# A change to a kernel

A Trainium2 kernel in Tile. Each change is traced through the code before it is run; then its result is given, and at the end why.

## The inputs

From the reference program:

~~~python
D_MODEL = 1024
BATCH = 1
SEQ = 256
DEPTH = 2
N_MIXERS = 2
HEAD_DIM = 128
GDN_HEADS = D_MODEL // HEAD_DIM
GDN_CONV = 4
GDN_CHUNK = 64
NSA_Q_HEADS = D_MODEL // HEAD_DIM
NSA_KV_HEADS = NSA_Q_HEADS // 4
CMP_LEN = 32
CMP_STRIDE = 16
SLC_BLOCK = 64
SLC_TOPK = 16
WINDOW = 512
NSA_Q_BLOCK = 64
MEM_TOKENS = 256
MEM_HEADS = 4
NUM_BUCKETS = 32
MAX_DISTANCE = 128
D_FF = ((8 * D_MODEL // 3 + 255) // 256) * 256
FFN_CONV = 3
MEM_WIDTH = MEM_HEADS * HEAD_DIM
MIX_WIDTH = D_MODEL + MEM_WIDTH
GDN_COLS = 4 * GDN_HEADS * HEAD_DIM + 2 * GDN_HEADS
NSA_KV_WIDTH = NSA_KV_HEADS * HEAD_DIM
NSA_COLS = NSA_Q_HEADS * HEAD_DIM + 6 * NSA_KV_WIDTH + 3 * NSA_Q_HEADS
N_GDN = (DEPTH + 1) // 2
N_NSA = DEPTH // 2
EPS = 1e-6
GRID_W = 64
CTX_LEN = 256
HEAD_DIM_2 = 64
ATTN_WIDTH = D_MODEL // 2
N_Q_HEADS = ATTN_WIDTH // HEAD_DIM_2
N_KV_HEADS = 2
Q_GROUP = N_Q_HEADS // N_KV_HEADS
KV_WIDTH = N_KV_HEADS * HEAD_DIM_2
ATTN_SCALE = HEAD_DIM_2 ** -0.5
Q_BLOCK = 128
N_MOD = 9
def setup_inputs(seed=0):
    out = dict(first_inputs(seed))
    for name, value in second_inputs(seed + 1).items():
        if name != "x":
            out[name + "_2"] = value
    return out
def setup_inputs(seed=0):
    import zlib
    import numpy as np
    out = dict(_drawn_inputs(seed))
    spreads = {}
    factors = {'norm_mix_w': 3.047,
     'norm_ffn_w': 2.767,
     'mem_norm_w': 8.0,
     'gdn_norm_w': 4.857,
     'nsa_cmp_pos_k': 8.0,
     'nsa_cmp_pos_v': 10.825,
     'ffn_conv_b': 4.04,
     'ctx_2': 5.216,
     'b_mod_2': 3.765,
     'qk_norm_g_2': 8.0,
     'pool_scale_2': 5.241,
     'v_norm_g_2': 5.536,
     'b_sp_2': 5.444,
     'rel_bias': 2.908}
    for name, (base, spread) in spreads.items():
        noise = np.random.default_rng([zlib.crc32(name.encode()), seed]).standard_normal(out[name].shape)
        drawn = base * np.exp(spread * noise) if base else spread * noise
        out[name] = __import__('jax').numpy.asarray(drawn.astype(out[name].dtype))
    for name, factor in factors.items():
        out[name] = (out[name] * factor).astype(out[name].dtype)
    return out
~~~

## The kernel

This version passes the check below. Parts that the changes do not touch are left out, as marked.

~~~python
import math
from contextlib import ExitStack, nullcontext
from itertools import chain
import numpy as np
import concourse.bass as bass
import concourse.tile as tile
from concourse import mybir
from concourse._compat import with_exitstack
F32 = mybir.dt.float32
F32R = mybir.dt.float32r
BF16 = mybir.dt.bfloat16
AF = mybir.ActivationFunctionType
OP = mybir.AluOpType
AX = mybir.AxisListType
P = 128
D = 1024
S = 256
KD = D // P
DFF = 2816
NFC = DFF // 256
EPS = 1e-6
NEG = -1.0e30
C_ID, C_TRIU, C_FLIP, C_MASK, C_ROPE, C_POOL = 0, 128, 256, 384, 544, 800
C_END = C_POOL + 2048
# ... lines 25 to 40 left out
    ss = np.stack([-si, si], 2).reshape(S, 64)
# ... lines 42 to 58 left out
def bc(ap, dim, n):
    return ap.unsqueeze(dim).to_broadcast([*ap.shape[:dim], n, *ap.shape[dim:]])
def view(ap, shape):
    names = "abcd"[:len(shape)]
    return ap.rearrange(f"p ({' '.join(names)}) -> p {' '.join(names)}", **dict(zip(names[1:], shape[1:])))
def interleave(gens, width):
    gens, live = list(gens), []
    while gens or live:
        while gens and len(live) < width:
            live.append(gens.pop(0))
        for g in list(live):
            if next(g, live) is live:
                live.remove(g)
def play(gens):
    for g in gens:
        next(g, None)
def pipeline(items, first, second, ahead):
    done = []
    for i in range(len(items) + ahead):
        if i < len(items):
            done.append(first(*items[i]))
        if i >= ahead:
            second(*items[i - ahead], done[i - ahead])
class Cols:
    def __init__(self, hi, lo):
        self.hi, self.lo = hi, lo
        self.rest = []
    def finish(self):
        while self.rest:
            self.rest.pop(0)()
    def k(self, k, sl=slice(None)):
        if sl.start != 0:
            self.finish()
        return self.hi[k // 4][:, k % 4, sl], self.lo[k // 4][:, k % 4, sl]
class Ahead:
    def __init__(self, load):
        self.load, self.w = load, None
    def start(self):
        if self.w is None:
            self.w = self.load()
        return self.w
class Net:
    def __init__(self, ctx, tc, a, out):
        self.ctx, self.tc, self.nc, self.a, self.out = ctx, tc, tc.nc, a, out
        pool = lambda name, **k: ctx.enter_context(tc.tile_pool(name=name, **k))
        self.cst = pool("cst", bufs=1)
        self.wp = pool("wp", bufs=3)
        self.pg = pool("pg", bufs=20)
        self.scp = pool("scp", bufs=8)
        self.sm = pool("sm", bufs=4)
        self.mp = pool("mp", bufs=2)
        self.ps = pool("ps", bufs=8, space=bass.MemoryType.PSUM)
        self.dr = pool("dr", bufs=1, space=bass.MemoryType.DRAM)
        self.n = 0
        self.fill = None
        self.hold = None
    def page(self, name, shape=(1024,), dt=F32):
        self.n += 1
        t = self.pg.tile([P, 1024], dt, tag="pg", name=f"{name}{self.n}")
        n = int(np.prod(shape))
        return t[:, :n] if len(shape) == 1 else view(t[:, :n], shape)
    def sc(self, dt=F32):
        self.n += 1
        return self.scp.tile([P, 512], dt, tag="sc", name=f"sc{self.n}")
    def small(self, tag, n, bufs=None):
        self.n += 1
        return self.sm.tile([P, n], F32, tag=tag, name=f"{tag}{self.n}", bufs=bufs)
    def bank(self, tag="ps"):
        self.n += 1
        return self.ps.tile([P, 512], F32, tag=tag, bufs=7 if tag == "ps" else 1, name=f"{tag}{self.n}")
    def cols(self, name):
        mk = lambda s: [self.page(name + s, (4, S), F32R) for _ in range(2)]
        return Cols(mk("h"), mk("l"))
    def first_constants(self):
        nc = self.nc
        self.c3 = self.cst.tile([P, 384], F32, name="c3")
# ... lines 135 to 138 left out
        self.pick = self.cst.tile([P, 34], F32, name="pick")
        nc.vector.memset(self.pick, 0.0)
        nc.vector.memset(self.pick[:, 1::2], 1.0)
        self.mhalf = self.cst.tile([P, 16], F32, name="mhalf")
        nc.vector.memset(self.mhalf, -0.5)
        self.phalf = self.cst.tile([P, 4], F32, name="phalf")
        nc.vector.memset(self.phalf, 0.5)
        self.vec = self.cst.tile([P, 512], F32, name="vec")
        self.vcol = {}
        self.vectors([("norm_mix_w", 16)], 3 * P + 88)
    def vectors(self, group, c0):
# ... lines 150 to 152 left out
        for name, n in group:
            if name[-1] in "01" and name.startswith("ffn_conv"):
                src = a[name[:-1]][int(name[-1])]
            else:
                src = a[name]
            nc.sync.dma_start(t[r:r + n], src.flatten().rearrange("(r c) -> r c", c=P))
# ... lines 159 to 163 left out
    def constants(self):
        nc = self.nc
        nc.sync.dma_start(self.c3[:, 128:384], self.a["cst"][:, 128:384])
        self.eye4 = self.cst.tile([P, 32], F32, name="eye4")
        nc.vector.tensor_reduce(self.eye4, self.ident.rearrange("p (j b) -> p b j", j=4), axis=AX.X, op=OP.add)
        self.ones = self.cst.tile([P, 4], F32, name="ones")
# ... lines 170 to 178 left out
    def v(self, name, o, n):
        c = self.vcol[name] + o
        return self.vec[:, c:c + n]
    def bcast(self, vec, out):
        self.nc.sync.dma_start(out, vec.unsqueeze(0).to_broadcast([P, vec.shape[0]]))
        return out
    def w(self, src, shape, pages=False):
        self.n += 1
        kk, n = shape
        raw = self.wp.tile([P, 2048], F32, tag="raw", name=f"raw{self.n}")[:, :kk * n]
        rv = view(raw, shape)
        srcs = src if isinstance(src, list) else [src]
        q = P // len(srcs)
        for i, x in enumerate(srcs):
# ... lines 193 to 195 left out
        else:
            hi, lo = (self.wp.tile([P, 2048], F32R, tag=f"w{x}", name=f"w{x}{self.n}")[:, :kk * n] for x in "hl")
            hi, lo = ([x[:, i * kk * n // 2:(i + 1) * kk * n // 2] for i in range(2)] for x in (hi, lo))
        m = kk * n // 2
        for i in range(2):
            rh = raw[:, i * m:(i + 1) * m]
            with self.held():
                self.nc.scalar.activation(hi[i], rh, AF.Copy)
            for j in range(2):
# ... lines 205 to 208 left out
    def wk(self, w, k, sl=slice(None)):
        return w[k][0][:, sl], w[k][1][:, sl]
    def split(self, hi, lo, src):
        self.nc.scalar.activation(hi, src, AF.Copy)
        self.nc.vector.tensor_tensor(lo, src, hi.bitcast(F32), op=OP.subtract)
    def held(self):
        return nullcontext() if self.hold is None else self.tc.issue_after(self.hold)
    def mm(self, *a, **k):
        self.last = self.nc.tensor.matmul(*a, **k).ins
    def tr(self, *a, **k):
        self.last = self.nc.tensor.transpose(*a, **k).ins
    def step(self, n=1):
        if self.fill is not None:
            with self.tc.issue_after(self.last):
                for _ in range(n):
                    next(self.fill, None)
    def steps(self):
        while True:
            self.step()
            yield
    def mm3(self, out, l, r, start, stop):
        mm = self.mm
        mm(out, l[0], r[0], start=start, stop=False)
        mm(out, l[0], r[1], start=False, stop=False)
        mm(out, l[1], r[0], start=False, stop=stop)
    def rstd(self, ss, n, scale, tag):
        r = self.small(tag, n)
        self.nc.vector.tensor_scalar(r, ss, scale, EPS, op0=OP.mult, op1=OP.add)
        self.nc.gpsimd.tensor_tensor(r, r, self.mhalf[:, :n], op=OP.pow)
        return r
    def sumsq(self, x):
        ss = self.small("ss", 2)
        for c in range(2):
            self.nc.scalar.activation(self.sc(BF16), x[:, c * 512:(c + 1) * 512], AF.Square, scale=1.0 / 32,
                                      accum_out=ss[:, c:c + 1])
        return ss
    def sumsq4(self, x, out):
        junk = self.sc()
        for i in range(4):
            self.nc.scalar.activation(junk[:, i * P:(i + 1) * P], x[:, i * P:(i + 1) * P], AF.Square,
                                      accum_out=out[:, i:i + 1])
    def row_rstd(self, ss):
        r = self.small("rr", 1)
        self.nc.vector.tensor_scalar(r, ss[:, 0:1], ss[:, 1:2], EPS, op0=OP.add, op1=OP.add)
        self.nc.gpsimd.tensor_tensor(r, r, self.mhalf[:, :1], op=OP.pow)
        return r
    def norm_t(self, x, t, outs, ss=None, later=False):
        nc = self.nc
        r = self.row_rstd(self.sumsq(x) if ss is None else ss)
        tok = slice(t * P, (t + 1) * P)
        xn = [self.sc() for _ in range(2)]
        nc.vector.tensor_scalar(xn[0], x[:, :512], r, None, op0=OP.mult)
        nc.scalar.activation(xn[1], x[:, 512:], AF.Copy, scale=r)
        if later:
            outs[0][2].rest.append(lambda: self.norm_cols(xn, tok, outs))
        else:
            self.norm_cols(xn, tok, outs)
    def norm_cols(self, xn, tok, outs):
        nc = self.nc
        for b in range(2):
            ps = view(self.transpose4([xn[b][:, k * P:(k + 1) * P] for k in range(4)]), (4, P))
            for gain, shift, o in outs:
                tmp = view(self.sc(), (4, P))
                for i in range(4):
                    k = 4 * b + i
                    g, f = gain[:, k:k + 1], 0.0 if shift is None else shift[:, k:k + 1]
                    if b == 0:
                        nc.vector.tensor_scalar(tmp[:, i], ps[:, i], g, f, op0=OP.mult, op1=OP.add)
                    else:
                        nc.scalar.activation(tmp[:, i], ps[:, i], AF.Identity, scale=g, bias=f)
                    if i % 2:
                        j = slice(i - 1, i + 1)
                        self.split(o.hi[b][:, j, tok], o.lo[b][:, j, tok], tmp[:, j])
    def transpose4(self, ins):
        ps = self.bank()
        for i, x in enumerate(ins):
            r, c = x.shape
            self.tr(ps[:c, i * P:i * P + r], x, self.ident[:r, :r])
        return ps
    def wcols(self, src, c0, n, pages=False):
        return self.w(src[:, c0:c0 + n].rearrange("(k p) c -> p k c", p=P), [KD, n], pages)
    def ws(self, w, h, f, out):
        sl = slice(f * P, (f + 1) * P)
        for k in range(KD):
            self.mm3(out, self.wk(w, k, sl), h.k(k), k == 0, k == KD - 1)
    def xs(self, w, h, t, out):
        sl = slice(t * P, (t + 1) * P)
        for k in range(KD):
            self.mm3(out, h.k(k, sl), w[k], k == 0, k == KD - 1)
    def feature_steps(self, src, c0, n, h, consume):
        for g in range(n // 256):
            w = self.wcols(src, c0 + g * 256, 256)
            ps = self.bank()
            for f in range(2):
                self.ws(w, h, f, ps[:, f * S:(f + 1) * S])
                if f:
                    consume(2 * g, ps)
                yield
    def feature_rows(self, *args):
        for _ in self.feature_steps(*args):
            pass
    def w512(self, src, c0, pages=False):
        return [self.w(src[q * 512:(q + 1) * 512, c0:c0 + 512].rearrange("(k p) c -> p k c", p=P), [4, 512], pages)
                for q in range(2)]
    def token_steps(self, src, c0, h, consume, w=None, halves=False):
        w = self.w512(src, c0) if w is None else w
        for t in range(2):
            ps = self.bank()
            for k in range(KD):
                self.mm3(ps, h.k(k, slice(t * P, (t + 1) * P)), w[k // 4][k % 4], k == 0, k == KD - 1)
                if halves and k == 3:
                    yield
            consume(t, ps)
            yield
    def token_rows(self, *args):
        for _ in self.token_steps(*args):
            pass
# ... lines 326 to 347 left out
    def down(self, *args, **kwargs):
        for _ in self.down_steps(*args, **kwargs):
            pass
    def down_steps(self, nk, wsrc, lhs, done, streams=1, ahead=None, between={}, steps=()):
        acc = {}
        pend = []
        def half(i, w, hs, t, s, c):
            h = hs[s][t]
            for k in range(2):
                cs = slice(c * 512, (c + 1) * 512)
                self.mm3(acc[s, t][c], (h[0][:, k], h[1][:, k]), self.wk(w, k, cs),
                         i == 0 and k == 0, i == nk - 1 and k == 1)
        def run(i, w, hs, t):
            for s in range(streams):
                if i == 0:
                    acc[s, t] = [self.bank("fill" if s and t and c else "ps") for c in range(2)]
                for c in range(2):
                    half(i, w, hs, t, s, c)
                    yield
        for i in range(nk):
            w = self.w(wsrc(i), [2, D], i == nk - 1)
            hs = [lhs(s, i) for s in range(streams)]
            yield from run(i, w, hs, 0)
            if i in steps:
                self.step()
            pend.append((i, w, hs))
            if i in between:
                between[i]()
            if 0 < i < nk - 2:
                yield from run(*pend.pop(0), 1)
            if ahead is not None and i == nk - 3:
                ahead.start()
        done(0, 0, acc[0, 0])
        for s in range(streams):
            for c in range(2):
                for p in pend:
                    half(*p, 1, s, c)
                    yield
            if s == 0:
                done(0, 1, acc[0, 1])
        self.late = [lambda s=s, t=t: done(s, t, acc[s, t]) for s in range(1, streams) for t in range(2)]
    def rows2(self, i, wsrc):
        return wsrc[i * 256:(i + 1) * 256].rearrange("(k p) c -> p k c", p=P)
    def ffn_ahead(self, w_up):
        return Ahead(lambda: [self.wcols(w_up, DFF + g * 256, 256, True) for g in range(2)])
    def ffn(self, hs, w_up, w_down, done, conv=None, first=None, ahead=None, between={}, middle=None, steps=()):
        nc = self.nc
        n = len(hs)
        pages = [self.page("hid") for _ in range((n * NFC + 1) // 2)]
        hid = [[pages[(s * NFC + g) // 2][:, (s * NFC + g) % 2 * 512:][:, :512] for g in range(NFC)] for s in range(n)]
        early, turns = {}, []
        if n == 1:
            w = first.start()
            vb = [self.bank() for _ in range(2)]
            for t in range(2):
# ... lines 403 to 405 left out
                if not t:
                    self.step()
                    hs[0].finish()
                    self.step()
                else:
                    turns.pop(0)()
                row = self.sc()
                nc.scalar.activation(row, ps, AF.Copy)
                def turn(t=t, row=row):
                    for g in range(2):
                        for f in range(2):
                            self.tr(vb[g][:, f * S + t * P:f * S + (t + 1) * P],
                                    row[:, (2 * g + f) * P:(2 * g + f + 1) * P], self.ident)
                turns.append(turn)
            early = {0: vb[0], 1: vb[1]}
        for g in range(NFC):
            if g in between:
                with self.tc.issue_after(self.last):
                    between[g]()
            gates, vals, w = [None] * n, [None] * n, [None] * 2
            order = [(half, s) for half in range(2) for s in reversed(range(n))]
            if g == 0:
                order.sort(key=lambda x: -x[1])
            for half, s in order:
                if half and g in early:
                    vals[0] = early[g]
                    continue
                if w[half] is None:
                    w[half] = self.wcols(w_up, half * DFF + g * 256, 256)
                ps = self.bank()
                for f in range(2):
                    self.ws(w[half], hs[s], f, ps[:, f * S:(f + 1) * S])
                    if turns:
                        turns.pop(0)()
                    if g in steps:
                        self.step()
                if half:
                    vals[s] = ps
                    continue
                y = gates[s] = self.sc()
                if conv is None:
                    nc.scalar.activation(y, ps, AF.Silu)
                    continue
                cw, cb = conv
                for f in range(2):
                    tap = lambda j: self.v(cw, j * 22 + 2 * g + f, 1)
                    p_, y_ = ps[:, f * S:(f + 1) * S], y[:, f * S:(f + 1) * S]
                    nc.scalar.activation(y_, p_, AF.Identity, scale=tap(2), bias=self.v(cb, 2 * g + f, 1))
                    for j in (1, 0):
                        d = 2 - j
                        nc.vector.scalar_tensor_tensor(y_[:, d:], p_[:, :S - d], tap(j), y_[:, d:],
                                                       op0=OP.mult, op1=OP.add)
                nc.scalar.activation(y, y, AF.Silu)
            for s in range(n):
                nc.vector.tensor_tensor(hid[s][g], vals[s], gates[s], op=OP.mult)
        def lhs(s, i):
            hi, lo = self.sc(F32R), self.sc(F32R)
            self.split(hi, lo, hid[s][i])
            hi, lo = view(hi, (2, S)), view(lo, (2, S))
            return [(hi[:, :, t * P:(t + 1) * P], lo[:, :, t * P:(t + 1) * P]) for t in range(2)]
        if middle is not None:
            middle()
        self.down(NFC, lambda i: self.rows2(i, w_down), lhs, done, n, ahead)
    def mem_norm(self, layer):
        h = self.cols("mem")
        for t in range(2):
            m = self.page("m")
            self.nc.sync.dma_start(m, self.a["mem"][0, t * P:(t + 1) * P])
            self.norm_t(m, t, [(self.v("mem_norm_w", layer * 8, 8), None, h)], None, True)
        return h
    def mem_kv(self, layer, h):
        nc = self.nc
        km, vm = self.page("km", (4, S)), self.page("vm", (2, 512))
        src = self.a["mem_w_kv"][layer]
        keys = self.feature_steps(src, 0, 512, h,
                                  lambda f0, ps: nc.scalar.activation(km[:, f0:f0 + 2], view(ps, (2, S)), AF.Copy))
        def steps():
            yield from keys
            yield from self.token_steps(src, 512, h, lambda t, ps: nc.scalar.activation(vm[:, t], ps, AF.Copy))
        return (km, vm), steps()
    def mem_attend(self, qm, kv):
        nc = self.nc
# ... lines 488 to 507 left out
    def softmax(self, s):
        nc = self.nc
        _, a, n = s.shape
        mx, sm = self.small("mx", 8), self.small("smx", 8)
        nc.vector.tensor_reduce(mx[:, :a], s, axis=AX.X, op=OP.max, negate=True)
        p = view(self.sc(), (a, n))
        for i in range(a):
            nc.scalar.activation(p[:, i], s[:, i], AF.Exp, bias=mx[:, i:i + 1], accum_out=sm[:, i:i + 1])
        nc.vector.reciprocal(sm[:, :a], sm[:, :a])
        for i in range(a):
            nc.vector.tensor_scalar(p[:, i], p[:, i], sm[:, i:i + 1], None, op0=OP.mult)
        return p
    def gdn(self, h, first):
# ... lines 521 to 524 left out
        G = 4
# ... lines 526 to 529 left out
        def zgate(c, w=None, halves=False):
            z.append(self.page("z", (2, 512)))
            return self.token_steps(src, 3 * D + c * 512, h, lambda t, ps: nc.scalar.activation(
                z[c][:, t], ps, AF.Silu), w, halves)
# ... lines 534 to 559 left out
        def decays():
            ps = self.bank()
            mm(ps[:, 0:16], self.triu, g, start=True, stop=True)
            mm(ps[:, 16:32], self.ones[:, 0:1].to_broadcast([P, P]), g, start=True, stop=True)
            nc.vector.tensor_copy(gc, ps[:, 0:16])
            tt(kd, ps[:, 16:32], gc, op=OP.subtract)
            nc.scalar.activation(kd, kd, AF.Exp)
            nc.scalar.activation(egc, gc, AF.Exp)
            ts(negc, egc, -1.0, None, op0=OP.mult)
        def conv_steps(j, nm):
            dst = [self.page(nm, (8, P)) for _ in range(2)]
            def conv(f0, ps):
                y = self.sc()
                for f in range(2):
                    tap = lambda i: self.v("gdn_conv_w", i * 24 + j * 8 + f0 + f, 1)
                    p_, y_ = ps[:, f * S:(f + 1) * S], y[:, f * S:(f + 1) * S]
                    nc.scalar.activation(y_, p_, AF.Copy, scale=tap(3))
                    for i in (2, 1, 0):
                        d = 3 - i
                        stt(y_[:, d:], p_[:, :S - d], tap(i), y_[:, d:], op0=OP.mult, op1=OP.add)
                for n in range(2):
                    nc.scalar.activation(dst[n][:, f0:f0 + 2], view(y, (2, S))[:, :, n * P:(n + 1) * P], AF.Silu)
# ... lines 582 to 584 left out
        LT, AT = {}, {}
# ... lines 586 to 623 left out
        def levels():
            two = [self.mp.tile([P, 2048], F32, tag="mraw", name=f"lev{i}") for i in range(2)]
            T, L, V = (two[0][:, i * 512:(i + 1) * 512] for i in range(3))
# ... lines 627 to 629 left out
            Q = [slice(32 * b, 32 * b + 32) for b in range(4)]
# ... lines 631 to 635 left out
            def masked(lev):
                m = ms[:, lev % 2]
                tt(heads(m), heads(L), bc(mask[:, lev * 32:(lev + 1) * 32], 1, 16), op=OP.mult)
                return m
# ... lines 640 to 731 left out
        KD_, NKV, U = flat(kT[0]), [flat(x) for x in vT], LT
# ... lines 733 to 799 left out
    def nsa_load(self):
        nc, a = self.nc, self.a
        tab, hot = self.rows = self.page("tab"), self.page("hot")
        nc.vector.memset(tab[0:33, 0:8], NEG)
        nc.sync.dma_start(tab[0:32, 0:8], a["rel_bias"])
        nc.sync.dma_start(hot[:33, :512], a["onehot"])
    def nsa_bias(self):
# ... lines 807 to 812 left out
        scratch = self.dr.tile([8, 512], F32, name="rev")
        nc.sync.dma_start(scratch, hot[:8, 512:])
        self.rows = []
# ... lines 816 to 820 left out
    def nsa_flip(self, i):
        o = self.page("bias")
        for j in range(2):
            sl = slice(j * 512, (j + 1) * 512)
            ps = self.bank()
            self.mm(ps, self.flip, self.rows[i][:, sl], start=True, stop=True)
            self.nc.scalar.activation(o[:, sl], ps, AF.Copy)
        self.bias.append(view(o, (8, P)))
    def compress(self, kc, pos, w1, w2, feature_major, o):
# ... lines 830 to 839 left out
        for hf in range(2):
            self.n += 1
            raw = view(self.wp.tile([P, 2048], F32, tag="raw", name=f"raw{self.n}")[:, :2048], (16, P))
# ... lines 843 to 854 left out
        hid = self.sc()[:, :30]
# ... lines 856 to 865 left out
    def nsa_ahead(self):
        return Ahead(lambda: [self.wcols(self.a["nsa_w_in"][0], c0, 256, True) for c0 in (1792, 2304)])
    def nsa(self, h, first):
# ... lines 869 to 900 left out
        gates, qm = self.tail_rows(src, 2560, 24, h)
        gates = gates.rearrange("p t c -> p (t c)")
        nc.scalar.activation(gates, gates, AF.Exp, scale=-1.0)
        ts(gates, gates, 1.0, None, op0=OP.add)
        nc.vector.reciprocal(gates, gates)
        gates = view(gates, (2, 8, 3))
        bias = self.bias
        qT = [self.page("q", (4, S)) for _ in range(2)]
        def queries(g):
            return self.feature_steps(src, g * 512, 512, h, lambda f0, ps: nc.scalar.activation(
                qT[g][:, f0:f0 + 2], two(ps), AF.Copy, scale=P ** -0.5))
        mix = [None, None]
        def unit(t, g):
# ... lines 914 to 973 left out
            for j in range(2):
                for k in range(t + 1):
# ... lines 976 to 978 left out
                    if first:
                        po = self.bank()
                    mm(po, *pend, start=first, stop=False)
                    pend, first = (vt[:, j, k, g * P:(g + 1) * P], pt), False
                    yield
            mm(po, *pend, start=False, stop=True)
            self.split(mix[t][0][:, hs], mix[t][1][:, hs], view(po, (4, P)))
        for _ in queries(0):
# ... lines 987 to 991 left out
        return mix, mo, {i: lambda x=x: play(x) for i, x in enumerate(
            [[C, m2, m3, C], [m2, m3, C, E], [m3, E], [E, E, E, E, E]])}
    def mixed(self, layer, mix, mo, done, ahead, between={}):
        order = (4, 5, 0, 1, 2, 3)
        def lhs(s, i):
            i = order[i]
            if i < 4:
                return [(m[0][:, 2 * i:2 * i + 2], m[1][:, 2 * i:2 * i + 2]) for m in mix]
            j = 2 * i - 8
            return [(m[:, 0, j:j + 2], m[:, 1, j:j + 2]) for m in mo]
        self.down(6, lambda i: self.rows2(order[i], self.a["w_out"][layer]), lhs, done, 1, ahead, between)
    def residual(self, rows, then, gates=None, scale=1.0):
        nc = self.nc
        def done(s, t, banks):
            ss = self.small("ss", 2)
            for c in range(2):
                cs = slice(c * 512, (c + 1) * 512)
                x = rows[s][t][:, cs]
                if gates is None:
                    nc.vector.tensor_tensor(x, x, banks[c], op=OP.add)
                else:
                    tmp = self.sc()
                    nc.vector.tensor_tensor(tmp, banks[c], gates[s][:, cs], op=OP.mult)
                    nc.vector.scalar_tensor_tensor(x, tmp, scale, x, op0=OP.mult, op1=OP.add)
                nc.scalar.activation(self.sc(BF16), x, AF.Square, scale=1.0 / 32, accum_out=ss[:, c:c + 1])
            then(s, t, ss)
        return done
    def norm_after(self, x, mods, gates=None, scale=1.0):
        out = []
        def then(s, t, ss):
            if not out:
                out.append(self.cols("h"))
            self.norm_t(x[t], t, [(*mods(), out[0])], ss, t == 1)
        return out, self.residual([x], then, gates, scale)
    def block1(self):
        nc, a = self.nc, self.a
        self.x = [self.cst.tile([P, D], F32, name=f"x{t}") for t in range(2)]
        x = self.x
        load = lambda t: nc.sync.dma_start(x[t], a["x"][0, t * P:(t + 1) * P])
        load(0)
        self.first_constants()
        first = Ahead(lambda: self.w512(a["gdn_w_in"][0], 3 * D))
        first.start()
        load(1)
        h = self.cols("h")
        for t in range(2):
            self.norm_t(x[t], t, [(self.v("norm_mix_w", 0, 8), None, h)], None, t == 1)
        def norm_to(name, o):
            return self.norm_after(x, lambda: (self.v(name, o, 8), None))
        mix, mo, rest = self.gdn(h, first)
        self.fill = self.mod_rows(0, range(1))
        f0, f1 = (self.ffn_ahead(a["ffn_w_up"][i]) for i in range(2))
        h, done = norm_to("norm_ffn_w", 0)
        self.mixed(0, mix, mo, done, f0, rest)
        h2, done = norm_to("norm_mix_w", 8)
        n0 = self.nsa_ahead()
        self.ffn(h, a["ffn_w_up"][0], a["ffn_w_down"][0], done, ("ffn_conv_w0", "ffn_conv_b0"), f0, n0,
                 {0: self.nsa_load, 3: self.nsa_bias, **{6 + i: lambda i=i: self.nsa_flip(i) for i in range(3)}})
        mix, mo, rest = self.nsa(h2[0], n0)
        h, done = norm_to("norm_ffn_w", 8)
        self.mixed(1, mix, mo, done, f1, rest)
        fin = self.bcast(a["final_norm_w"], self.page("fin"))
        out = []
        def final(s, t, ss):
            r = self.row_rstd(ss)
            nc.vector.scalar_tensor_tensor(x[t], x[t], r, fin, op0=OP.mult, op1=OP.mult)
            if not out:
                out.append(self.cols("h"))
            self.norm_t(x[t], t, [(*self.mods(0, 0, 0), out[0])], None, t == 1)
        self.ffn(h, a["ffn_w_up"][1], a["ffn_w_down"][1], self.residual([x], final), ("ffn_conv_w1", "ffn_conv_b1"), f1, None,
                 {0: self.ctx_load, 2: lambda: self.ctx_rows(0), 4: lambda: self.hc.finish(), 5: lambda: self.ctx_rows(1),
                  7: lambda: self.hc.finish()})
        self.h = out[0]
        self.fill = chain(self.mod_sums(0, range(2, 9)), self.mod_sums(1, range(2)))
    def mod_init(self):
        nc = self.nc
        self.cc = self.cst.tile([P, KD, 32], F32, name="cc")
        cv = self.cc.rearrange("p k (r j) -> p k r j", j=2)
        for j, n in enumerate(("c_2", "c_ctx_2")):
            nc.scalar.activation(cv[:, :, :, j], bc(self.v(n, 0, 8), 2, 16), AF.Silu)
        self.modd = [self.dr.tile([2, 9 * D], F32, name=f"mod{i}") for i in range(2)]
        self.modc = [self.cst.tile([P, 2 - i, 72], F32, name=f"modc{i}") for i in range(2)]
    def mod_rows(self, layer, groups):
        nc, a = self.nc, self.a
        w = a["w_mod_2"][layer]
        blocks = [(g, 4 if g < 4 else 2, k0) for g in groups for k0 in range(0, KD, 1 if g < 4 else 2)]
        raws = []
        def load():
            g, nb, k0 = blocks[len(raws)]
            self.n += 1
            kk = 4 // nb
            raws.append(view(self.mp.tile([P, 2048], F32, tag="mraw", name=f"mraw{self.n}"), (kk, nb * 512)))
            nc.sync.dma_start(raws[-1], w[k0 * P:(k0 + kk) * P, g * 2048:g * 2048 + nb * 512].rearrange(
                "(k p) c -> p k c", p=P))
        load()
        for n, (g, nb, k0) in enumerate(blocks):
            if n + 1 < len(blocks):
                load()
            if k0 == 0:
                ps = self.bank("fill")
            kk = 4 // nb
            for k in range(kk):
# ... lines 1094 to 1096 left out
            if k0 + kk == KD:
                yield from self.mod_out(layer, ps, range(2 * g, 2 * g + nb // 2), 512)
            else:
                yield
    def mod_sums(self, layer, js):
# ... lines 1102 to 1105 left out
        def load():
            j, k0 = blocks[len(raws)]
            self.n += 1
            raws.append(view(self.mp.tile([P, 2048], F32, tag="mraw", name=f"mraw{self.n}"), (2, D)))
            nc.sync.dma_start(raws[-1], w[k0 * P:(k0 + 2) * P, j * D:(j + 1) * D].rearrange("(k p) c -> p k c", p=P))
        load()
        for n, (j, k0) in enumerate(blocks):
            if n + 1 < len(blocks):
                load()
            if k0 == 0:
                self.n += 1
                sums = [self.page("sum")]
                if layer == 0 and j < 5:
                    sums.append(self.mp.tile([P, D], F32, tag="sum", bufs=1, name=f"sum{self.n}"))
            for k in range(2):
                for i, x in enumerate(sums):
                    c = self.cc[:, k0 + k, i:i + 1]
                    if k0 + k == 0:
                        nc.vector.tensor_scalar(x, raws[n][:, k], c, None, op0=OP.mult)
                    else:
                        nc.vector.scalar_tensor_tensor(x, raws[n][:, k], c, x, op0=OP.mult, op1=OP.add)
                if k or len(sums) > 1:
                    yield
            if k0 + 2 < KD:
                continue
            ps = self.bank("fill")
            for i, x in enumerate(sums):
                for b in range(4):
                    self.mm(ps[32 * b:32 * b + 32, :256], self.pick[:, 1 - i:33 - i],
                            x[:, b * 256:(b + 1) * 256], start=i == 0, stop=i == len(sums) - 1,
                            tile_position=(0, 32 * b))
            yield from self.mod_out(layer, ps, (j,), 256)
    def mod_out(self, layer, ps, js, n):
        nc = self.nc
        bm = self.a["b_mod_2"][layer]
# ... lines 1141 to 1143 left out
        m = self.mp.tile([P, 512], F32, tag="mb", name=f"mb{self.n}")[:np_, :n]
# ... lines 1145 to 1149 left out
        yield
        ps = self.bank("fill")
        for i in range(ni):
            self.tr(ps[:, i * P:i * P + np_], m[:, i * P:(i + 1) * P], self.ident[:np_, :np_])
# ... lines 1154 to 1161 left out
        yield
    def mods(self, layer, j, c=0):
        o = self.modc[layer][:, c]
        return o[:, (3 * j + 1) * 8:(3 * j + 2) * 8], o[:, 3 * j * 8:(3 * j + 1) * 8]
    def gate(self, layer, j, c=0):
        return self.bcast(self.modd[layer][c, j * D:(j + 1) * D], self.page("gate"))
    def gates2(self):
        g = self.mp.tile([P, 2 * D], F32, tag="mraw", name="gates2")
        return [self.bcast(self.modd[0][c, 2 * D:3 * D], g[:, c * D:(c + 1) * D]) for c in range(2)]
    def mixer_a(self, hs, first, out):
# ... lines 1172 to 1197 left out
        def head_scale(x, n):
            sq = view(self.sc()[:, :n * 64], (n, 64))
            ss = self.small("mx", 8)[:, :n]
            o = view(self.sc()[:, :n * 64], (n, 64))
            nc.scalar.activation(sq, x, AF.Square)
            nc.vector.tensor_reduce(ss, sq, axis=AX.X, op=OP.add)
            r = self.rstd(ss, n, 1.0 / 64, "rso")
            tt(o, x, bc(r, 2, 64), op=OP.mult)
            return o
        def rotate(x, n, t, j, out):
            o, y = (view(self.sc()[:, :n * 64], (n, 64)) for _ in range(2))
            hv = lambda z: z.rearrange("p n (r b d) -> p n r b d", r=2, b=2)
            sv = tab[:, t, j, 1].rearrange("p (r b d) -> p r b d", r=2, b=2)
            for r in range(2):
                for b in range(2):
                    tt(hv(y)[:, :, r, b], hv(x)[:, :, r, 1 - b], bc(sv[:, r, b], 1, n), op=OP.mult)
            nc.gpsimd.tensor_tensor(o, x, bc(tab[:, t, j, 0], 1, n), op=OP.mult)
            tt(out, o, y, op=OP.add)
        def queries(t, ps):
            x = head_scale(view(ps, (8, 64)), 8)
            q2 = q2s[:, t]
            rotate(x, 8, t, 0, q2.rearrange("p (i j d) -> p j i d", j=2, d=64))
            return q2
        def put_queries(t, q2):
            tp = self.transpose4([q2[:, i * P:(i + 1) * P] for i in range(4)])
            nc.scalar.activation(qT[:, :, t * P:(t + 1) * P], view(tp, (4, P)), AF.Copy, scale=0.125)
        def keys_in(s, t):
            ps = self.bank()
            self.xs(wkv, hs[1 - s], t, ps[:, :S])
            return ps
        def keys(s, t, ps):
            nc.scalar.activation(vt[:, 2 * s + t], ps[:, 128:256], AF.Copy)
            x = head_scale(view(ps[:, :P], (2, 64)), 2)
            k = kr[:, s, t]
            if s:
                rotate(x, 2, t, 1, view(k, (2, 64)))
            else:
                tt(view(k, (2, 64)), x, bc(gq[:, 1], 1, 2), op=OP.mult)
            return k
        def put_keys(s, ks):
            tp = self.transpose4(ks)
            nc.vector.tensor_copy(kT[:, s * S:(s + 1) * S], tp[:, :S])
        def rows(w, t):
            ps = self.bank()
            for k in range(KD):
                self.mm3(ps, h.k(k, slice(t * P, (t + 1) * P)), w[k // 4][k % 4], k == 0, k == KD - 1)
            return ps
# ... lines 1245 to 1263 left out
        self.fill = chain(self.mod_rows(1, (3,)), self.mod_sums(1, range(2, 6)), self.mod_rows(1, (4,)))
        mix = [[self.page("mix", (8, P), F32R) for _ in range(2)] for _ in range(2)]
        hold = []
        def pooled(g):
            ps = self.bank()
            for k in range(2):
                mm(ps[:, :S], pl[:, k, g * P:(g + 1) * P], avg[k][:, g], start=k == 0, stop=k == 1)
            m = self.sc()
            hold.append(nc.scalar.activation(m[:, :S], ps[:, :S], AF.Copy).ins)
            return m
        def pool_out(g, m):
            ps = self.bank()
            mm(ps[:, :S], pw[:, g * P:(g + 1) * P], m[:, :S], start=True, stop=True)
            sc = self.v("pool_scale_2", g, 1)
            for t in range(2):
                hi, lo, p_ = mix[t][0][:, 4 + g], mix[t][1][:, 4 + g], ps[:, t * P:(t + 1) * P]
                nc.scalar.activation(hi, p_, AF.Copy, scale=sc)
                nc.vector.scalar_tensor_tensor(lo, p_, sc, hi.bitcast(F32), op0=OP.mult, op1=OP.subtract)
# ... lines 1282 to 1322 left out
        A, B, C, E, F, G, H, I = (attend(t, i) for t in range(2) for i in range(4))
# ... lines 1324 to 1327 left out
    def mixer_c(self, h, first):
        nc, a = self.nc, self.a
        mm = self.mm
        src = a["w_in_c_2"][0]
        mix = [[self.page("mix", (8, P), F32R) for _ in range(2)] for _ in range(2)]
        v = [self.page("v") for _ in range(2)]
        for c in range(2):
            rows = self.token_steps(src, D + c * 512, h, lambda t, ps: nc.scalar.activation(
                v[t][:, c * 512:(c + 1) * 512], ps, AF.Gelu_apprx_tanh), None if c else first.start())
            next(rows)
            if not c:
                self.step()
                h.finish()
                self.step()
            play([rows])
        wsT, bsp = self.wsT, self.bsp
        for t in range(2):
            r = self.row_rstd(self.sumsq(v[t]))
            nc.vector.tensor_scalar(v[t], v[t], r, None, op0=OP.mult)
        def mul(f0, ps):
            u = self.sc()
            nc.scalar.activation(u, ps, AF.Gelu_apprx_tanh)
            ps = self.bank()
            for f in range(2):
                for t in range(2):
                    mm(ps[:, t * S + f * P:t * S + (f + 1) * P], v[t][:, (f0 + f) * P:(f0 + f + 1) * P],
                       wsT[:, f0 + f], start=True, stop=True)
            m = self.sc()
            for f in range(2):
                pv = lambda x: view(x, (2, 2, P))[:, :, f]
                nc.vector.scalar_tensor_tensor(pv(m), pv(ps), self.v("v_norm_g_2", f0 + f, 1),
                                               bc(bsp[:, (f0 + f) * P:(f0 + f + 1) * P], 1, 2),
                                               op0=OP.mult, op1=OP.add)
            for t in range(2):
                mt = view(m, (2, 2, P))[:, t]
                nc.vector.tensor_tensor(mt, mt, view(u, (2, 2, P))[:, :, t], op=OP.mult)
                self.split(mix[t][0][:, f0:f0 + 2], mix[t][1][:, f0:f0 + 2], mt)
        self.feature_rows(src, 0, D, h, mul)
        return mix
    def mixer_c_load(self):
        self.wsp = self.page("ws", (8, P))
        self.nc.sync.dma_start(self.wsp, self.a["w_sp_2"][0].rearrange("g p q -> p g q"))
        self.bsp = self.bcast(self.a["b_sp_2"][0].flatten(), self.page("bsp"))
    def mixer_c_consts(self):
        nc, ws = self.nc, self.wsp
        self.wsT = self.page("wsT", (8, P))
        for g in range(2):
            tp = self.transpose4([ws[:, 4 * g + i] for i in range(4)])
            nc.scalar.activation(self.wsT[:, 4 * g:4 * g + 4], view(tp, (4, P)), AF.Copy)
    def ctx_load(self):
        self.step(99)
        ctx = self.mp.tile([P, 2 * D], F32, tag="mraw", name="ctx")
        self.ctxt = [ctx[:, t * D:(t + 1) * D] for t in range(2)]
        for t in range(2):
            self.nc.sync.dma_start(self.ctxt[t], self.a["ctx_2"][0, t * P:(t + 1) * P])
    def ctx_rows(self, t):
        if t == 0:
            self.hc = self.cols("hc")
        self.norm_t(self.ctxt[t], t, [(*self.mods(0, 0, 1), self.hc)], None, True)
    def block2(self):
        nc, a = self.nc, self.a
        x = self.x
        rows, gates = [x], []
        outs = []
        def then0(s, t, ss):
            if len(outs) == s:
                outs.append(self.cols("h"))
            self.norm_t(rows[s][t], t, [(*self.mods(0, 1, s), outs[s])], ss, s == 1 or t == 1)
        def norm_to(gate, scale, mods):
            return self.norm_after(x, lambda: self.mods(*mods), [self.gate(*gate)], scale)
        ma = Ahead(lambda: self.w512(a["w_in_a_2"][0], 0, True))
        def middle():
            self.step(99)
            self.ctx_load()
            rows.append(self.ctxt)
            gates.extend(self.gates2())
        self.ffn([self.h, self.hc], a["ffn_w13_2"][0, 0], a["ffn_w2_2"][0, 0],
                 self.residual(rows, then0, gates, 0.5), None, None, ma, {}, middle, range(0, NFC))
        wo = a["w_out_a_2"][0]
        lhs = lambda mix, i: [(m[0][:, 2 * i:2 * i + 2], m[1][:, 2 * i:2 * i + 2]) for m in mix]
        def wsrc(i):
            i = (i + 2) % 4
            if i < 2:
                return [wo[(4 * j + 2 * i) * 64:(4 * j + 2 * i + 2) * 64].rearrange("(k p) c -> p k c", p=64)
                        for j in range(2)]
            return self.rows2(i, wo)
        up, dn = a["ffn_w13_2"], a["ffn_w2_2"]
        f01, f10, f11 = (self.ffn_ahead(w) for w in (up[0, 1], up[1, 0], up[1, 1]))
        mc = Ahead(lambda: self.w512(a["w_in_c_2"][0], D, True))
        h, done = norm_to((0, 5), 1.0, (0, 2))
        self.mixer_a(outs, ma, lambda mix: self.down_steps(4, wsrc, lambda s, i: lhs(mix, (i + 2) % 4), done, 1, f01, steps=range(4)))
        h2, done = norm_to((0, 8), 0.5, (1, 0))
        self.ffn(h, up[0, 1], dn[0, 1], done, None, f01, f10, steps=range(2, 5))
        h, done = norm_to((1, 2), 0.5, (1, 1))
        self.ffn(h2, up[1, 0], dn[1, 0], done, None, f10, mc, steps=range(1, 4), between={2: self.mixer_c_load, 5: self.mixer_c_consts})
        mix = self.mixer_c(h[0], mc)
        h, done = norm_to((1, 5), 1.0, (1, 2))
        self.down(4, lambda i: self.rows2(i, a["w_out_c_2"][0]), lambda s, i: lhs(mix, i), done, 1, f11)
        def store(s, t, ss):
            for c in range(2):
                cs = slice(c * 512, (c + 1) * 512)
                nc.sync.dma_start(self.out[0, t * P:(t + 1) * P, cs], x[t][:, cs])
        last = []
        def middle():
            self.step(99)
            last.append(self.gate(1, 8))
        self.ffn(h, up[1, 1], dn[1, 1], self.residual([x], store, last, 0.5), None, f11, middle=middle)
_INS = ['x', 'mem', 'rel_bias', 'norm_mix_w', 'norm_ffn_w', 'final_norm_w', 'mem_norm_w', 'mem_w_kv', 'w_out',
        'gdn_w_in', 'gdn_conv_w', 'gdn_a_log', 'gdn_dt_bias', 'gdn_norm_w', 'nsa_w_in', 'nsa_cmp_pos_k',
# ... lines 1437 to 1441 left out
def network(ctx, tc, a, out):
    net = Net(ctx, tc, a, out)
    net.block1()
    net.block2()
def arrays_of(inputs):
    arrays = {f"in_{n}_dram": np.ascontiguousarray(inputs[n]) for n in _INS}
    arrays["in_cst_dram"], arrays["in_onehot_dram"] = shape_constants()
    return arrays
def build(arrays):
    import concourse.bacc as _bacc
    nc = _bacc.Bacc("TRN2", target_bir_lowering=False, num_devices=1)
    a = {}
    for name, v in arrays.items():
        a[name[3:-5]] = nc.dram_tensor(name, v.shape, mybir.dt.from_np(v.dtype), kind="ExternalInput").ap()
    out = nc.dram_tensor("out_0_dram", (1, S, D), F32, kind="ExternalOutput").ap()
    with tile.TileContext(nc) as tc:
        network(tc, a, out)
    return nc
def kernel(**inputs):
    from concourse.bass_utils import run_bass_kernel_spmd as _run
    arrays = arrays_of(inputs)
    nc = build(arrays)
    r = _run(nc, [arrays], core_ids=[0])
    return r.results[0]["out_0_dram"]
~~~

## The check

Each version is built for the chip and then run in the instruction-level simulator with its race detector on. The run must end, and the outputs must be finite and agree with the reference within bounds. A version can fail by a data race, a semaphore race, a deadlock, NaN or inf, wrong values, a read of memory that it has not written, or a refusal by the build. The simulator fills memory that was never written with NaN and refuses most reads of bytes that still belong to an earlier tile. Tile gives a tile its slot at its first write; tiles of one tag take their slots in the order in which the code first writes them, while other ready work may be reordered; a deadlock over slots is found when the kernel is built.

## Change 1, to the kernel above

~~~diff
--- before.py
+++ after.py
@@ -110,7 +110,8 @@
         self.ps = pool("ps", bufs=8, space=bass.MemoryType.PSUM)
         self.dr = pool("dr", bufs=1, space=bass.MemoryType.DRAM)
         self.n = 0
-        self.fill = None
+        self.fill = self.behind = None
+        self.soon = []
         self.hold = None
     def page(self, name, shape=(1024,), dt=F32):
         self.n += 1
@@ -219,7 +220,7 @@
         self.last = self.nc.tensor.transpose(*a, **k).ins
     def step(self, n=1):
         if self.fill is not None:
-            with self.tc.issue_after(self.last):
+            with self.tc.issue_after(self.last), self.tc.issue_after(self.behind or self.last):
                 for _ in range(n):
                     next(self.fill, None)
     def steps(self):
@@ -260,7 +261,8 @@
         nc.vector.tensor_scalar(xn[0], x[:, :512], r, None, op0=OP.mult)
         nc.scalar.activation(xn[1], x[:, 512:], AF.Copy, scale=r)
         if later:
-            outs[0][2].rest.append(lambda: self.norm_cols(xn, tok, outs))
+            queue = self.soon if later == "soon" else outs[0][2].rest
+            queue.append(lambda: self.norm_cols(xn, tok, outs))
         else:
             self.norm_cols(xn, tok, outs)
     def norm_cols(self, xn, tok, outs):
@@ -381,6 +383,8 @@
         for s in range(streams):
             for c in range(2):
                 for p in pend:
+                    if self.soon and c and p is pend[-2]:
+                        self.soon.pop()()
                     half(*p, 1, s, c)
                     yield
             if s == 0:
@@ -457,7 +461,7 @@
                                                        op0=OP.mult, op1=OP.add)
                 nc.scalar.activation(y, y, AF.Silu)
             for s in range(n):
-                nc.vector.tensor_tensor(hid[s][g], vals[s], gates[s], op=OP.mult)
+                self.behind = nc.vector.tensor_tensor(hid[s][g], vals[s], gates[s], op=OP.mult).ins
         def lhs(s, i):
             hi, lo = self.sc(F32R), self.sc(F32R)
             self.split(hi, lo, hid[s][i])
@@ -1021,7 +1025,7 @@
         def then(s, t, ss):
             if not out:
                 out.append(self.cols("h"))
-            self.norm_t(x[t], t, [(*mods(), out[0])], ss, t == 1)
+            self.norm_t(x[t], t, [(*mods(), out[0])], ss, t == 1 or "soon")
         return out, self.residual([x], then, gates, scale)
     def block1(self):
         nc, a = self.nc, self.a
@@ -1057,7 +1061,7 @@
             nc.vector.scalar_tensor_tensor(x[t], x[t], r, fin, op0=OP.mult, op1=OP.mult)
             if not out:
                 out.append(self.cols("h"))
-            self.norm_t(x[t], t, [(*self.mods(0, 0, 0), out[0])], None, t == 1)
+            self.norm_t(x[t], t, [(*self.mods(0, 0, 0), out[0])], None, t == 1 or "soon")
         self.ffn(h, a["ffn_w_up"][1], a["ffn_w_down"][1], self.residual([x], final), ("ffn_conv_w1", "ffn_conv_b1"), f1, None,
                  {0: self.ctx_load, 2: lambda: self.ctx_rows(0), 4: lambda: self.hc.finish(), 5: lambda: self.ctx_rows(1),
                   7: lambda: self.hc.finish()})
@@ -1128,6 +1132,7 @@
                     yield
             if k0 + 2 < KD:
                 continue
+            yield
             ps = self.bank("fill")
             for i, x in enumerate(sums):
                 for b in range(4):
@@ -1392,7 +1397,7 @@
         def then0(s, t, ss):
             if len(outs) == s:
                 outs.append(self.cols("h"))
-            self.norm_t(rows[s][t], t, [(*self.mods(0, 1, s), outs[s])], ss, s == 1 or t == 1)
+            self.norm_t(rows[s][t], t, [(*self.mods(0, 1, s), outs[s])], ss, s == 1 or t == 1 or "soon")
         def norm_to(gate, scale, mods):
             return self.norm_after(x, lambda: self.mods(*mods), [self.gate(*gate)], scale)
         ma = Ahead(lambda: self.w512(a["w_in_a_2"][0], 0, True))
@@ -1402,7 +1407,7 @@
             rows.append(self.ctxt)
             gates.extend(self.gates2())
         self.ffn([self.h, self.hc], a["ffn_w13_2"][0, 0], a["ffn_w2_2"][0, 0],
-                 self.residual(rows, then0, gates, 0.5), None, None, ma, {}, middle, range(0, NFC))
+                 self.residual(rows, then0, gates, 0.5), None, None, ma, {}, middle, range(1, NFC))
         wo = a["w_out_a_2"][0]
         lhs = lambda mix, i: [(m[0][:, 2 * i:2 * i + 2], m[1][:, 2 * i:2 * i + 2]) for m in mix]
         def wsrc(i):
@@ -1417,9 +1422,9 @@
         h, done = norm_to((0, 5), 1.0, (0, 2))
         self.mixer_a(outs, ma, lambda mix: self.down_steps(4, wsrc, lambda s, i: lhs(mix, (i + 2) % 4), done, 1, f01, steps=range(4)))
         h2, done = norm_to((0, 8), 0.5, (1, 0))
-        self.ffn(h, up[0, 1], dn[0, 1], done, None, f01, f10, steps=range(2, 5))
+        self.ffn(h, up[0, 1], dn[0, 1], done, None, f01, f10, steps=range(2, 7))
         h, done = norm_to((1, 2), 0.5, (1, 1))
-        self.ffn(h2, up[1, 0], dn[1, 0], done, None, f10, mc, steps=range(1, 4), between={2: self.mixer_c_load, 5: self.mixer_c_consts})
+        self.ffn(h2, up[1, 0], dn[1, 0], done, None, f10, mc, steps=range(1, 3), between={2: self.mixer_c_load, 5: self.mixer_c_consts})
         mix = self.mixer_c(h[0], mc)
         h, done = norm_to((1, 5), 1.0, (1, 2))
         self.down(4, lambda i: self.rows2(i, a["w_out_c_2"][0]), lambda s, i: lhs(mix, i), done, 1, f11)
~~~

### Trace

1. The hunks, in order.
- `__init__`: `self.behind` and `self.soon` are new; no memory.
- `step`: a second `issue_after` on `self.behind or self.last`.
- `norm_t`: `later == "soon"` queues `norm_cols` on `self.soon`. Touches two `sc` tiles and one `ps` bank per half.
- `down_steps`: pops `self.soon` before one of the closing `half` calls.
- `ffn`: keeps the `.ins` of the `hid` multiply.
- `norm_after`, `final`, `then0`: t=0 becomes "soon".
- `mod_sums`: one more `yield` before `bank("fill")`; the `sum` page lives across it.
- Step ranges: `range(0, NFC)` to `range(1, NFC)`, `range(2, 5)` to `range(2, 7)`, `range(1, 4)` to `range(1, 3)`. These decide when `modc` and `modd` are written.

2. Is the queue popped every time? `pend` is popped only for `0 < i < nk - 2`. With nk=11: i=0 leaves [0], i=1 leaves [1], i=8 leaves [8], i=9 gives [8,9], i=10 gives [8,9,10]. With nk=6 it ends as [3,4,5]; with nk=4 as [1,2,3]. So `pend[-2]` exists and is the middle entry. `done(0, 0, acc[0, 0])` fills the queue before the loop; at s=0, c=1, second entry, it is popped. Each `down` leaves it empty, so a later `down` cannot pop a foreign closure. `store` queues nothing, and the `self.soon and` test skips it.

3. Which calls get which value? For t=1 the expression is `True`, and `True == "soon"` is false, so the closure goes to `rest` as before. In `then0`, s=1 gives `True` for both t. Only (s,t)=(0,0) is "soon", so one entry at most. The initial calls of `block1` and `mem_norm` keep booleans.

4. Can a consumer read the t=0 columns before they are written? `Cols.k` does not call `finish` for `sl.start == 0`, so t=0 must already be emitted. The pop comes before `done(0, 1, ...)` and before `down_steps` ends, and readers of the new `h` are emitted after that. Closed by `self.soon.pop()()`. The closure binds `xn`, `tok` and `outs` of its own call, and gain and shift APs were taken when `norm_t` ran.

5. Do slots run out because `xn` lives longer? `half` creates no tile, so in a plain `down` the first-write order of `sc` is unchanged: hi/lo of i=10, residual scratch, the two `xn`, then the `tmp` tiles. One stream: three pending entries hold 6 `sc`, `xn` takes 2, total 8. `tmp` for b=0 needs a slot, and `xn[0]` is released once its four transposes are done; they depend only on `xn`, the identity and a bank. No cycle there.
With two streams the pending entries want 12 `sc` for 8 slots. The t=1 halves of i=8 need nothing from i=10 and can be scheduled first; the transposes added among them carry no ordering edge that blocks this.

6. Banks with two streams: acc takes 8, seven `ps` and one "fill". `done(0,0)` reads two and releases them, and the transposes come after that. The order of `ps` first writes is the same as before. The transposes interrupt the accumulation of `acc[0,1]`, but in another bank; two live tiles never share one, so no accumulate bits of that group are cleared. The Trainium skill's PSUM page makes that clearing a matter of bank and quadrant.

7. In `mixer_a` the `down_steps` generator may be interleaved with attention; those lines are left out (`attend`). `lhs` there takes `mix` pages, not `sc`, so `xn` holds 2 of 8 slots and nothing pending holds more. No visible cycle.

8. Could the new edge in `step` make a cycle? `self.behind` is a VectorE instruction already traced, and the edge goes from later VectorE fill instructions to it. The `hid` multiply reads `vals` and `gates`, never a fill result of a later step. So the edge points backward in code. Before the first `ffn` multiply, `behind` is None and `self.last` is given twice, a repeated edge of the same direction. `.ins` is used the same way in `hold.append(...)`. Nesting of `issue_after` already occurs through `between` and `ctx_load`.

9. Are modulation chunks complete before their readers? First fill: layer 0, chunks 2 to 4, two sums: 8 yields, the new one, and two visible in `mod_out`, 11 each, 33. Chunks 5 to 8: 4+1+2=7, 28. Layer 1, chunks 0 and 1: 14. Total 75. `range(1, NFC)` gives 10 groups times 8 steps, 80; moreover `middle` runs `self.step(99)` before `gates2`. Closed.

10. Second fill, set in `mixer_a`: `mod_rows(1,(3,))` gives chunks 6 and 7 in 7+2=9 steps; chunks 2 to 5 now cost 7 each, formerly 6; then chunk 8. Visible steps: 4 in the `down_steps` of `mixer_a`, 2 early in the next `ffn`, then `range(2, 7)` at 4 each, 20 (formerly 12). Before `gate(1,2)`: 26 against 16 needed; formerly 18 against 15.
Next `ffn`: 2 early, g=1 gives 2 because its value half is early, g=2 gives 4. Total 34; `mods(1,1)` needs chunks 3 and 4, 9+21=30. Formerly 30 against 27.
`mixer_c` adds 2: 36, and `gate(1,5)` needs 9+28=37. A shortfall of one?

11. The same count on the passing code gives 4+2+12+2+10+2=32 against 9+24=33, also short by one. So the left-out lines supply a further step, or the needed write precedes the last yield. Either term is the same in both versions: the change adds 8 and removes 4 steps, net +4, and adds 4 yields through chunk 5. The margin at `gate(1,5)` is exactly that of the version that passes, so chunk 5 is complete there. Earlier readers gain margin (+8 against +1, then +4 against +3). Chunk 8 is covered by `step(99)` in the last `middle`.

12. The `sum` page held over the new yield: in the down of the (1,0) `ffn`, `bsp` and `wsT` 2, gate 1, `mc` 8, last weight 4, new `h` 4, sum 1 is 20 of 20 once `hid` is released. The last weight is released by the pending halves, which do not need `h`. So even a suspended sum fits. The fill bank is requested later in the code than the sums, and no `down` uses "fill" while this fill is unfinished, since the two-stream one comes before this fill is set in `mixer_a`.

13. Weighing: the riskiest access is the read of layer 1 chunk 5 by `gate(1,5)`, closed by the balance of four steps against four yields in steps 10 and 11. The deferred `norm_cols` is closed by the pop before `done(0, 1, ...)`. What remains is slot order inside the left-out part of `mixer_a`. No fault was found; the forecast is that the version passes.

Verdict before the run: it passes the check (chance of passing: 88 in 100).

### Result

The version passed the check.

## Why change 1 passed

A near version produced NaN or inf:

~~~text
NonfiniteError: mod1_294 has 131072 nan elements, 100%
~~~

From that version to this one (the hunks that bear on the fault; 9 others are left out):

~~~diff
--- before.py
+++ after.py
@@ -1419,7 +1423,7 @@
         self.mixer_a(outs, ma, lambda mix: self.down_steps(4, wsrc, lambda s, i: lhs(mix, (i + 2) % 4), done, 1, f01, steps=range(4)))
         h2, done = norm_to((0, 8), 0.5, (1, 0))
-        self.ffn(h, up[0, 1], dn[0, 1], done, None, f01, f10, steps=range(2, 5))
+        self.ffn(h, up[0, 1], dn[0, 1], done, None, f01, f10, steps=range(2, 7))
         h, done = norm_to((1, 2), 0.5, (1, 1))
-        self.ffn(h2, up[1, 0], dn[1, 0], done, None, f10, mc, steps=range(1, 4), between={2: self.mixer_c_load, 5: self.mixer_c_consts})
+        self.ffn(h2, up[1, 0], dn[1, 0], done, None, f10, mc, steps=range(1, 3), between={2: self.mixer_c_load, 5: self.mixer_c_consts})
         mix = self.mixer_c(h[0], mc)
         h, done = norm_to((1, 5), 1.0, (1, 2))
~~~

The easiest place to break was `gate(1,5)`, which reads chunk 5 of `self.modd[1]` after `mixer_c`. The fill that writes it advances only at `step` calls, while the new `yield` in `mod_sums` costs one more step for each of chunks 2 to 5. `steps=range(2, 7)` keeps it right: 8 further steps, less the 4 given up by `range(1, 3)`, pay for those 4 yields.

By the printed lines the total is 4+2+20+2+6+2 = 36, and the last yield of chunk 5 is the 37th. The 36th step ends at the first `yield` of `mod_out`. The write of `modd` therefore likely stands before it, in left-out lines.

The near version differs in nine further hunks that are not printed. In the printed one it has `range(2, 5)` and `range(1, 4)`, and since that hunk does not add the `yield`, the near version likely has it already. By the printed lines the ranges give 32 steps. With the `yield`, chunk 5 begins after 9+21 = 30, and `mod_out` had not begun. The message's 131072 elements are 128 × 1024, the size of one broadcast gate row, all NaN. The message does not name the reader; `gate(1,5)` is likely, since by the printed lines `gate(1,2)` had 18 steps for 16 and `gate(1,8)` follows `step(99)`.

The rule is from the code: a generator's write exists only once enough steps have been taken. The section on the check states that memory never written is filled with NaN.

On a chip. No chip run of this version is shown, and a pass in the simulator leaves that open.

The trace in hindsight. Steps 10 and 11 decided it: by the printed lines 36 steps against 37 yields, a margin equal to the earlier 32 against 33. Recounted, these hold, as do the 75 yields and 80 steps of step 9 and the `pend` lists of step 2.



Step 11's "chunk 5 is complete there" rested on left-out lines: the printed count reaches only the first yield of `mod_out`, enough if the `modd` write precedes it. Step 7 also rested on left-out lines of `mixer_a`. The result settles both for the simulator, along with the slot order in step 5 and the edges in step 8.

To carry over. When a `yield` is added to a generator that is advanced by counted steps, recount the steps taken before each reader of what it writes. A reader with no closing `step(99)` before it has only that margin.
